# A change to a kernel

A Trainium2 kernel in raw Bass. Each change is traced through the code before it is run; then its result is given, and at the end why.

## The inputs

From the reference program:

~~~python
D_MODEL = 1024
BATCH = 1
SEQ = 512
DEPTH = 2
N_A_LAYERS = DEPTH // 2
N_B_LAYERS = DEPTH - N_A_LAYERS
SSM_GROUP = 16
SSM_GROUPS = D_MODEL // SSM_GROUP
SSM_STATE = 64
SSM_CHUNK = 128
DT_MIN = 1e-3
DT_MAX = 1e-1
HEAD_DIM = 64
N_HEADS = D_MODEL // HEAD_DIM
N_KV_HEADS = N_HEADS // 4
GQA_GROUP = N_HEADS // N_KV_HEADS
WINDOW = 128
ATTN_BLOCK = 128
ROPE_THETA = 500000.0
ROT_DIM = HEAD_DIM // 4
D_FF = 4 * D_MODEL
PLE_DIM = 256
RMS_EPS = 1e-6
NEG_INF = -1e30
RET_HEADS = 8
RET_DK = 64
RET_DV = 128
RET_CHUNK = 128
CONV_W = 1024
CONV_K = 3
MLA_HEADS = 8
MLA_NOPE = 128
MLA_ROPE = 64
MLA_DV = 128
Q_LORA = 384
KV_LORA = 256
ROPE_BASE = 10000.0
EPS = 1e-6
N_EVEN = (DEPTH + 1) // 2
N_ODD = DEPTH // 2
RET_QK = RET_HEADS * RET_DK
RET_V = RET_HEADS * RET_DV
EVEN_SPLITS = (RET_QK, RET_QK, RET_V, RET_V, CONV_W, CONV_W, CONV_W, CONV_W)
EVEN_IN = sum(EVEN_SPLITS)
EVEN_MIX = RET_V + CONV_W
MLA_QK = MLA_NOPE + MLA_ROPE
MLA_V = MLA_HEADS * MLA_DV
def setup_inputs(seed=0):
    out = dict(first_inputs(seed))
    for name, value in second_inputs(seed + 1).items():
        if name != "x":
            out[name + "_2"] = value
    return out
def setup_inputs(seed=0):
    import zlib
    import numpy as np
    out = dict(_drawn_inputs(seed))
    spreads = {}
    factors = {'norm_mix': 3.442,
     'ssm_lambda_re': 8.0,
     'kv_norm': 5.161,
     'attn_sinks': 3.323,
     'norm_ple': 8.0,
     'post_norm_2': 2.852,
     'even_conv_b_2': 8.0,
     'ret_gn_2': 5.016,
     'q_a_norm_2': 8.0,
     'kv_a_norm_2': 4.708}
    for name, (base, spread) in spreads.items():
        noise = np.random.default_rng([zlib.crc32(name.encode()), seed]).standard_normal(out[name].shape)
        drawn = base * np.exp(spread * noise) if base else spread * noise
        out[name] = __import__('jax').numpy.asarray(drawn.astype(out[name].dtype))
    for name, factor in factors.items():
        out[name] = (out[name] * factor).astype(out[name].dtype)
    return out
~~~

## The kernel

This version passes the check below. Parts that the changes do not touch are left out, as marked.

~~~python
from contextlib import ExitStack
import numpy as np
import concourse.bass as bass
from concourse import mybir
F32 = mybir.dt.float32
FR = mybir.dt.float32r
I32 = mybir.dt.int32
ALU = mybir.AluOpType
ACT = mybir.ActivationFunctionType
AX_X = mybir.AxisListType.X
P = 128
TOK = 512
D = 1024
KT = D // P
# ... lines 15 to 19 left out
GR, GH, NST = 64, 16, 64
ST = P // GH
# ... lines 22 to 27 left out
HD, NKV, GQA, WIN = 64, 4, 4, 128
NB = TOK // P
RH, RDK = 8, 64
MH, MN, MR = 8, 128, 64
QL, KL = 384, 256
RING = 4
SLOTS = 4
SLOTS1 = 6
LEAD = RING - 1
HIDDEN = ("BC", "AC")
# ... lines 38 to 46 left out
S0, SEG0, OUT0, NSTR, SEGS = {}, {}, {}, {}, {}
_s = _g = _o = 0
for _name, _n, _k in PHASES:
    S0[_name], SEG0[_name], OUT0[_name], NSTR[_name], SEGS[_name] = _s, _g, _o, _n, _k
    _s, _g, _o = _s + _n, _g + _n * _k, _o + N_OUT.get(_name, _n * _k)
NS = _s
assert NS % RING == 0
XT = {}
_x = 0
for _name, _n in [("p0", 2), ("y", 8), ("mlp0", 8), ("hid0_0", 8), ("hid0_1", 8), ("hid0_2", 8), ("hid0_3", 8), ("gate0", 8),
                  ("kvq", 16), ("o", 8), ("p1", 2), ("mlp1", 8), ("hid1_0", 8), ("hid1_1", 8), ("hid1_2", 8), ("hid1_3", 8),
                  ("gate1", 8), ("even", 8), ("conv", 8), ("ret", 8), ("odd", 8), ("lat", 5), ("oo", 8)]:
    XT[_name] = _x
# ... lines 60 to 66 stand in the diff
NCC = _c
GC = {}
_c = 0
for _name, _n in [("mix1", 8), ("kvn", 8), ("mlp0", 8), ("mlp1", 8), ("ple0", 8), ("ple1", 8), ("fin", 8), ("pre0", 8), ("pre1", 8),
                  ("post0", 8), ("post1", 8), ("gn", 8), ("qa", 3), ("kva", 2), ("cw", 24), ("cb", 8), ("sink", 16)]:
    GC[_name] = slice(_c, _c + _n)
    _c += _n
# ... lines 74 to 82 left out
        self.eng, self.sem, self.n, self.at = eng, sem, 0, None
    def now(self):
        return self.n if self.at is None else self.n + self.at[0] * self.at[1]
    def link(self, ins):
        ins.then_inc(self.sem, 1)
        self.n += 1
        self.eng.wait_ge(self.sem, self.now())
    def each(self, i, per):
        self.at, self.first = (i, per), self.n
# ... lines 92 to 94 left out
def program(nc, a):
    with ExitStack() as top:
        def sem(name):
            return top.enter_context(nc.semaphore(name))
        def area(stack, name, shape, dt=F32):
            return stack.enter_context(nc.sbuf_tensor(name, shape, dt))
        ps = top.enter_context(nc.psum_tensor("ps", [P, 8, 512], F32))
        NRM, SX, SY, SZ = 4, 5, 6, 7
        QB = (SZ, NRM)
        raw = area(top, "raw", [P, RING, D])
        cst = area(top, "cst", [P, NCC])
# ... lines 106 to 143 left out
        with ExitStack() as p0:
            X = {"P": tuple(area(p0, "P" + part, [P, 2, TOK], FR) for part in "hl")}
        h = area(main, "h", [P, KT, TOK])
        rcos = area(main, "rcos", [P, TOK])
        rsin = area(main, "rsin", [P, TOK])
        ev = area(main, "ev", [P, 2, TOK])
        sg = area(main, "sg", [P, TOK])
        sq = area(main, "sq", [P, TOK])
        acc = area(main, "acc", [P, TOK])
# ... lines 153 to 155 left out
        def pair(stack, name, tiles=KT):
            X[name] = (area(stack, name + "h", [P, tiles, TOK], FR), area(stack, name + "l", [P, tiles, TOK], FR))
        pair(main, "A")
        with ExitStack() as st:
# ... lines 160 to 163 left out
            with ExitStack() as st2:
                q1 = area(st2, "q1", [P, 8, TOK])
                k1 = area(st2, "k1", [P, 2, TOK + P])
                kv1 = area(st2, "kv1", [P, 4, TOK])
                v1 = area(st2, "v1", [P, NB, 256])
                rope1 = area(st2, "rope1", [P, 2, TOK])
# ... lines 170 to 172 left out
            with ExitStack() as st2:
                q2 = area(st2, "q2", [P, 4, TOK])
                k2 = area(st2, "k2", [P, 4, TOK])
                v2 = area(st2, "v2", [P, NB, D])
                sgr = area(st2, "sgr", [P, KT, TOK])
                cu = area(st2, "cu", [P, TOK + 2])
                cy = area(st2, "cy", [P, TOK])
# ... lines 180 to 190 stand in the diff
            qr = area(st, "qr", [P, 4, TOK])
            krz = area(st, "krz", [P, 2, TOK])
            kr = krz[:, 0, :]
# ... lines 194 to 196 left out
            with ExitStack() as st2:
# ... lines 198 to 205 left out
        evac = sem("evac")
# ... lines 207 to 212 left out
        sq_made = sem("sq_made")
        hsq_made = sem("hsq_made")
        nrm_ps = sem("nrm_ps")
# ... lines 216 to 222 stand in the diff
        dve_ch, act_ch = sem("dve_ch"), sem("act_ch")
        in_cst, in_lam, in_bc, in_x, in_d = sem("in_cst"), sem("in_lam"), sem("in_bc"), sem("in_x"), sem("in_d")
        in_h, in_p, in_pos = sem("in_h"), sem("in_p"), sem("in_pos")
        in_a1, in_rt, in_cm = sem("in_a1"), sem("in_rt"), sem("in_cm")
        fin, out_sem = sem("fin"), sem("out_sem")
        tabs, ang, sq_x, ss_x, ss_ps, std_x, u_ready = (sem(n) for n in ("tabs", "ang", "sq_x", "ss_x", "ss_ps", "std_x", "u_ready"))
# ... lines 229 to 235 left out
        sc_ps, sc_out, p_ready, pt_ps, pt_ready, o_ps, o_out = (sem(n) for n in ("sc_ps", "sc_out", "p_ready", "pt_ps", "pt_ready", "o_ps", "o_out"))
# ... lines 237 to 239 left out
        def C(name):
            return cst[:, CC[name]]
        def gain(name, m):
            return gp[:, GC[name].start + m:GC[name].start + m + 1]
# ... lines 244 to 246 left out
        PAIRS = U1 // 2
        U3 = MH * NB
        MSCALE = float(MN + MR) ** -0.5
# ... lines 250 to 287 left out
        MX, NG, SUM, RC = range(4)
# ... lines 289 to 293 left out
        def _(sp):
            sp.dma_start(lam[:, :, :], a["lam"]).then_inc(in_lam, 16)
            sp.dma_start(cst[:, :], a["cst"]).then_inc(in_cst, 16)
            sp.dma_start(gp[:, :], a["gp"]).then_inc(in_cst, 16)
            sp.dma_start(bB[:, :, :], a["bc"][:, 0:2, :]).then_inc(in_bc, 16)
            sp.dma_start(u[:, :, :], a["xch"]).then_inc(in_x, 16)
            sp.dma_start(gch[:, :], a["gch"]).then_inc(in_d, 16)
            sp.dma_start(blk[:, :], a["blk"]).then_inc(in_d, 16)
            sp.dma_start(bC[:, :, :], a["bc"][:, 2:4, :]).then_inc(in_bc, 16)
            sp.dma_start(d16[:, :, :], a["d16"]).then_inc(in_d, 16)
            for r in range(RING):
                sp.dma_start(raw[:, r, :], a["w"][r, :, :]).then_inc(raw_in[r], 16)
            def change_over(dst, src, done):
                for b in range(2):
                    sp.dma_start(dst[64 * b:64 * b + 64, :], src[64 - 64 * b:128 - 64 * b, :]).then_inc(done, 16)
            for sl in range(NSL):
                sp.wait_ge(v_sb, sl + 1)
                if sl:
                    sp.wait_ge(z_ready, sl)
                change_over(vsw, vsb, vp)
                if sl == NSL - 2:
                    sp.wait_ge(e_ready, NSL)
                    sp.dma_start(p_raw, a["p"][0, :, :, :]).then_inc(in_p, 16)
                sp.wait_ge(z_ready, sl + 1)
                if sl:
                    sp.wait_ge(s_ready, sl)
                change_over(zsw, z2, zp)
            toeplitz(sp, 1, range(ST))
            sp.wait_ge(s_ready, NSL)
            sp.dma_start(rcos[:, :].bitcast(I32), a["pos"].partition_broadcast(P)).then_inc(in_pos, 16)
            def next_strip(i, r):
                sp.wait_ge(lo_ready, RING * i + (r - RING + 1))
                sp.dma_start(raw[:, r, :], a["w"][RING * i + r, :, :]).then_inc(raw_in[r], 16)
            for r in range(RING):
                next_strip(1, r)
            sp.wait_ge(y_ps, NSL)
# ... lines 330 to 338 stand in the diff
                sp.wait_ge(fin, m + 1)
                sp.dma_start(a["out"][m, :, :], h[:, m, :]).then_inc(out_sem, 16)
            sp.wait_ge(out_sem, 16 * KT)
        @block.gpsimd
        def _(pool):
# ... lines 344 to 353 left out
                nc.gpsimd.tensor_tensor(X["P"][1][:, k, :], p_raw[:, k, :], X["P"][0][:, k, :].bitcast(F32), ALU.subtract).then_inc(x_lo, 1)
# ... lines 355 to 360 left out
        def _(act):
# ... lines 362 to 419 left out
            for sl in range(NSL):
# ... lines 421 to 432 left out
                nc.scalar.copy(vsb[:, :], ps[:, SX, :]).then_inc(v_sb, 1)
# ... lines 434 to 443 left out
            def gelu(half):
                pair, b = half // 2, half % 2
                act.wait_ge(y_ps, half + 1)
# ... lines 447 to 468 left out
            ahead("proj0", 0)
            ahead("proj0", 1)
# ... lines 471 to 477 stand in the diff
                ahead("glu", 2 * m + 1)
                o = OUT0["glu"] + 2 * m
# ... lines 480 to 482 left out
                high("A", m, h[:, m, :], gain("mlp0", m))
                answer(nc.scalar.activation(sq[:, :], h[:, m, :], ACT.Square))
            def mlp(layer):
                root(D)
                for kind, c in (("up", 0), ("up", 1), ("down", 0), ("up", 2), ("down", 1), ("up", 3), ("down", 2), ("down", 3)):
                    name = f"{kind}{layer}_{c}"
                    if kind == "up":
                        dst = X[HIDDEN[layer][c % 2]][0]
                        with act.Fori(0, 8 // RING) as i:
                            for j in range(RING):
                                ahead_loop(name, i, j)
                                act.wait_ge(evac, OUT0[name] + RING * i + j + 1)
                                nc.scalar.activation(sg[:, :], ev[:, 0, :], ACT.Square)
                                nc.scalar.activation(dst[:, RING * i + j, :], ev[:, 0, :], ACT.Square).then_inc(x_hi, 1)
# ... lines 497 to 501 left out
                    else:
                        for m in range(KT):
                            ahead(name, m)
                            act.wait_ge(evac, OUT0[name] + m + 1)
                            high("B", m, h[:, m, :], gain(f"ple{layer}", m))
                            answer(nc.scalar.activation(sq[:, :], h[:, m, :], ACT.Square))
            def gate(layer):
                ahead(f"gate{layer}", 0)
                root(D)
                for m in range(KT):
# ... lines 512 to 515 left out
                    act.wait_ge(evac, OUT0[f"gate{layer}"] + m + 1)
# ... lines 517 to 546 left out
            def exp1(pair):
                asked()
                for un in (2 * pair, 2 * pair + 1):
                    for n in range(2):
                        last = nc.scalar.activation(sm1[:, un % SLOTS1, n, :], sm1[:, un % SLOTS1, n, :], ACT.Exp, bias=stats(un, NG)[:, n:n + 1],
                                                    scale=float(HD) ** -0.5, accum_out=stats(un, SUM)[:, n:n + 1])
# ... lines 553 to 588 left out
            E0 = OUT0["even"]
# ... lines 590 to 667 left out
            def exp3(un):
                n, q0 = (un % NB + 1) * P, 8 * (un % SLOTS)
                asked()
                answer(nc.scalar.activation(sm3[:, un % SLOTS, 0:n], sm3[:, un % SLOTS, 0:n], ACT.Exp, bias=cols[:, q0 + 1:q0 + 2],
                                            scale=MSCALE, accum_out=cols[:, q0 + 2:q0 + 3]))
# ... lines 673 to 696 left out
        def _(pe):
# ... lines 698 to 704 left out
            def short_strip(name, l, per, k_tiles, x, xt, x0=0, banks=None):
                slot = (S0[name] + l) % RING
                pe.wait_ge(lo_ready, S0[name] + l + 1)
                for q in range(per):
                    o = OUT0[name] + per * l + q
                    bank = o % RING if banks is None else banks[q]
# ... lines 711 to 724 left out
                        last = nc.tensor.transpose(ps[:, 2 + half, g * P:(g + 1) * P], E[:, sl % 2, 4 * half + g, :], C("ident"))
# ... lines 726 to 748 left out
            def outputs_of(pair):
# ... lines 750 to 754 left out
                for g in range(SG):
                    half = 2 * pair + g // 4
# ... lines 757 to 772 left out
                    last = nc.tensor.transpose(ps[:, SY + t // 4, t % 4 * P:(t % 4 + 1) * P], yt[:, pair % 2, t, :, :].rearrange("p g h -> p (g h)"), C("ident"))
# ... lines 774 to 784 left out
            def strip(name, l, j, x, xt, step=1, each=None):
                slot, bank = (S0[name] + j) % RING, (OUT0[name] + j) % RING
# ... lines 787 to 795 left out
            def first_strips(name, n, x, xt, step=1, each=None):
                pe.wait_ge(lo_ready, S0[name] + n)
                pe.wait_ge(evac, OUT0[name] + n - RING)
# ... lines 799 to 806 left out
            def strip_part(name, l, part, x, bank=NRM, ahead=0):
                slot = (S0[name] + l) % RING
                if part == 0:
                    pe.wait_ge(lo_ready, S0[name] + l + 1)
                    pe.wait_ge(evac, OUT0[name] + l - ahead)
# ... lines 812 to 817 left out
                last = nc.tensor.matmul(ps[:, NRM, :], C("ones"), squares[k % 2][:, :], start=(k == 0), stop=(k == KT - 1))
# ... lines 819 to 829 left out
            def norm(src=None, bank=NRM):
                nrm[0] += 1
                pe.wait_ge(ssq_ready, nrm[0])
                nc.tensor.matmul(ps[:, bank, :], C("ones"), acc[:, :] if src is None else src, start=True, stop=True).then_inc(nrm_ps, 1)
            def mlp(layer):
                for kind, c in (("up", 0), ("up", 1), ("down", 0), ("up", 2), ("down", 1), ("up", 3), ("down", 2), ("down", 3)):
                    if kind == "up":
                        strips(f"up{layer}_{c}", MLP_IN[layer], XT[f"mlp{layer}"], between=None if c else norm)
# ... lines 838 to 845 stand in the diff
                return last
            short_strip("proj0", 1, 4, 2, "P", XT["p0"])
            strips("glu", "B", XT["y"], n=16)
            mlp(0)
            first_strips("kv", 3, "A", XT["kvq"])
# ... lines 851 to 872 stand in the diff
                if pair:
                    pe.wait_ge(sc_out, pair)
                for k in range(2):
                    n = pair % 2 * 2 + k
                    for b in range(2):
                        r = slice(64 * b, 64 * b + 64)
                        last = nc.tensor.matmul(ps[:, b, k * 256:(k + 1) * 256], q1[r, m, n * P:(n + 1) * P],
                                                k1[r, m // 4, n * P:(n + 2) * P], start=True, stop=True)
                last.then_inc(sc_ps, 1)
            def values1(pair):
# ... lines 883 to 888 left out
                for k in range(2):
                    n = pair % 2 * 2 + k
                    for kb in range(2):
                        if n + kb == 0:
                            continue
                        for b in range(2):
                            v = v1[:, n + kb - 1, m // 4 * P + 64 * b:m // 4 * P + 64 * b + 64]
                            last = nc.tensor.matmul(ps[64 * b:64 * b + 64, SX + m % 2, n * P:(n + 1) * P], v,
# ... lines 897 to 899 left out
            for half in range(2):
                for part in range(2):
                    query_half(1, half, part)
# ... lines 903 to 918 stand in the diff
                if pair:
                    pe.wait_ge(pt_ready, 2 * pair)
                for un in (2 * pair, 2 * pair + 1):
                    for k in range(4):
                        last = nc.tensor.transpose(ps[:, 2 + un % 2, k * P:(k + 1) * P], sm1[:, un % SLOTS1, k // 2, k % 2 * P:(k % 2 + 1) * P], C("ident"))
                    last.then_inc(pt_ps, 1)
# ... lines 925 to 931 left out
            def even(l):
                strip("even", l, l, "C", XT["even"])
            first_strips("even", 3, "C", XT["even"])
            nrm[0] += 1
            norm(acc2)
            nc.tensor.matmul(ps[:, SX, :], C("ones"), acc[:, :], start=True, stop=True).then_inc(nrm_ps, 1)
            for l in range(3, 8):
# ... lines 939 to 947 stand in the diff
                        pe.wait_ge(vt_done, 2 + m - 1)
                    transposes(ev[:, (m - 1) % 2, :], SZ).then_inc(vt_ps, 1)
            pe.wait_ge(evac, OUT0["even"] + 16)
            pe.wait_ge(vt_done, 2 + 7)
            transposes(ev[:, 1, :], SZ).then_inc(vt_ps, 1)
            with pe.Fori(0, 8 // RING) as i:
                for j in range(RING):
                    strip("even", 16 + RING * i + j, 16 + j, "C", XT["even"])
            pe.wait_ge(rope_done, 18)
            pe.wait_ge(vt_done, 10)
            def ret_scores(jp):
# ... lines 959 to 961 left out
                transposes(k2[:, jp, :], SX).then_inc(rk_ps, 1)
# ... lines 963 to 1001 left out
            with pe.Fori(0, 2) as i:
                for j in range(8):
                    slot, bank = (S0["eout"] + j) % RING, (OUT0["eout"] + j // 2) % RING
                    pe.wait_ge(lo_ready, S0["eout"] + j + 1 + 8 * i)
                    if j % 2 == 0:
                        pe.wait_ge(evac, OUT0["eout"] + j // 2 - RING + 1 + 4 * i)
                    x, xt = ("A", XT["conv"]) if j % 2 == 0 else ("C", XT["ret"])
                    for k in range(KT):
                        if j < 2:
                            pe.wait_ge(x_lo, xt + k + 1)
                        last = product(slot, k, bank, X[x][0][:, k, :], X[x][1][:, k, :], j % 2 == 0 and k == 0, j % 2 == 1 and k == KT - 1)
                    last.then_inc(seg_done, 1)
            norm()
            first_strips("odd", 2, "A", XT["odd"], each=add_squares)
            for l in range(2, NSTR["odd"]):
# ... lines 1017 to 1023 stand in the diff
            norm()
            for l in range(NSTR["kvb"]):
                short_strip("kvb", l, 4, 2, "L", XT["lat"], 3)
# ... lines 1027 to 1033 stand in the diff
                    pe.wait_ge(vt_done, 10 + m - 1)
                else:
                    pe.wait_ge(vt_done, 10)
                transposes(sm3[:, m % SLOTS, :], (SZ, NRM)[m % 2]).then_inc(vt_ps, 1)
            pe.wait_ge(evac, OUT0["mgate"])
            def scores3(un):
                hh, n = un // NB, un % NB
                pe.wait_ge(rope_done, 19 + hh // 2 + 1)
                if un >= 2:
                    pe.wait_ge(sc_out, PAIRS + un - 1)
                keys, qs = (n + 1) * P, slice(n * P, (n + 1) * P)
                nc.tensor.matmul(ps[:, un % 2, 0:keys], qn[:, hh, qs], kn[:, hh, 0:keys], start=True, stop=False)
                nc.tensor.matmul(ps[:, un % 2, 0:keys], qr[:, hh // 2, qs], krz[:, hh % 2, 0:keys], start=False, stop=True).then_inc(sc_ps, 1)
# ... lines 1047 to 1059 left out
            for un in range(U3):
# ... lines 1061 to 1066 left out
                transposes(sm3[:, un % SLOTS, :], 2 + un % 2, un % NB + 1).then_inc(pt_ps, 1)
# ... lines 1068 to 1073 left out
        def _(dve):
# ... lines 1075 to 1126 left out
            while m < ST:
                ab_r, ab_i = (over(pw[:, m, :], 1, m) for pw in (pwr, pwi))
                s1, s2 = (bt[:, k * 256:k * 256 + GR * m].rearrange("p (r g) -> p r g", r=m) for k in range(2))
                cmul(pwr[:, m + 1:2 * m + 1, :], pwi[:, m + 1:2 * m + 1, :], pwr[:, 1:m + 1, :], pwi[:, 1:m + 1, :], ab_r, ab_i, s1, s2)
                m *= 2
            s1, s2 = (bt[:, k * 512:k * 512 + GR * ST].rearrange("p (r g) -> p r g", r=ST) for k in range(2))
# ... lines 1133 to 1196 left out
            for sl in range(NSL):
                if sl in (NSL // 2, NSL - 1):
                    b = int(sl == NSL - 1)
                    dve.wait_ge(k_out, b + 1)
                    V.tensor_tensor(kst[0:GH, b, :, :], kst[0:GH, b, :, :], skip[:, b, :, :], ALU.add).then_inc(kst_ready, 1)
# ... lines 1202 to 1215 left out
            def bank(name, o):
                return ps[:, (OUT0[name] + o) % RING, :]
            def low(dst, m, src, g=None):
                xs[0] += 1
                dve.wait_ge(x_hi, xs[0])
                hi, lo = X[dst][0][:, m, :].bitcast(F32), X[dst][1][:, m, :]
                if g is None:
                    V.tensor_tensor(lo, src, hi, ALU.subtract).then_inc(x_lo, 1)
                else:
                    V.scalar_tensor_tensor(lo, src, g, hi, ALU.mult, ALU.subtract).then_inc(x_lo, 1)
            adds = [0]
            def start_sum():
                V.memset(acc[:, :], 0.0).then_inc(acc_add, 1)
                adds[0] += 1
            def add_square(last):
                dve.wait_ge(acc_add, adds[0])
                V.tensor_tensor(acc[:, :], acc[:, :], sq[:, :], ALU.add).then_inc(ssq_ready if last else acc_add, 1)
                adds[0] += not last
            def root(dst=rstd):
                nrm[0] += 1
                dve.wait_ge(nrm_std, nrm[0])
                ch.link(V.reciprocal(dst[:, :], std[:, :]))
# ... lines 1238 to 1244 stand in the diff
                V.tensor_tensor(dst, s1, s2, ALU.add).then_inc(rope_done, 1)
            def feature_lows(pair):
# ... lines 1247 to 1259 left out
            for m in range(4):
                out_ready("proj0", m)
                V.tensor_copy(ple[:, m, :], ps[:, (0, 1, NRM, SX)[m], :]).then_inc(evac, 1)
            feature_lows(3)
            for m in range(4, KT):
                out_ready("proj0", m)
                V.tensor_copy(ple[:, m, :], bank("proj0", m)).then_inc(evac, 1)
# ... lines 1267 to 1273 left out
            for m in range(KT + 1):
# ... lines 1275 to 1280 left out
                if m < KT:
                    answered()
                    out_ready("glu", 2 * m + 1)
                    V.tensor_tensor(ev[:, 0, :], bank("glu", 2 * m + 1), sg[:, :], ALU.mult).then_inc(evac, 2)
# ... lines 1285 to 1288 left out
            def mlp(layer):
                root()
                for kind, c in (("up", 0), ("up", 1), ("down", 0), ("up", 2), ("down", 1), ("up", 3), ("down", 2), ("down", 3)):
# ... lines 1292 to 1308 left out
                    else:
                        dve.wait_ge(evac, OUT0[name])
                        start_sum()
                        for m in range(KT):
                            out_ready(name, m)
                            V.tensor_tensor(h[:, m, :], bank(name, m), h[:, m, :], ALU.add).then_inc(evac, 1)
                            dve.wait_ge(evac, OUT0[name] + m + 1)
# ... lines 1316 to 1318 left out
            def gate(layer):
# ... lines 1320 to 1322 left out
                    ch.link(V.tensor_tensor(finpre, gp[:, GC["fin"]], gp[:, GC["pre0"]], ALU.mult))
# ... lines 1324 to 1336 left out
                for m in range(KT + 1):
# ... lines 1338 to 1341 left out
                    if m < KT:
                        answered()
                        ch.link(V.tensor_tensor(ev[:, 1, :], sg[:, :], ple[:, m, :], ALU.mult))
                        ask(V.tensor_tensor(h[:, m, :], h[:, m, :], ev[:, 1, :], ALU.add))
                        dve.wait_ge(to_act, asks[0])
            mlp(0)
            gate(0)
            for m in range(KT):
# ... lines 1350 to 1355 stand in the diff
            scaled("q", 0, q1[:, 0, :])
            dve.wait_ge(evac, OUT0["q"] + 1)
# ... lines 1358 to 1367 stand in the diff
                V.tensor_scalar(sm1[:, s0:s0 + 2, :, 256], over(gp[:, g0:g0 + 2], 2, 2), float(HD) ** 0.5, None, ALU.mult)
                dve.wait_ge(sc_ps, pair + 1)
                V.tensor_tensor(sm1[:, s0:s0 + 2, :, 0:256], ps[:, 0:2, :].rearrange("p b (n k) -> p b n k", n=2), over(msk, 1, 2), ALU.add).then_inc(sc_out, 1)
                dve.wait_ge(sc_out, pair + 1)
                ch.link(V.tensor_reduce(pair_stats(pair, MX), sm1[:, s0:s0 + 2, :, :], AX_X, ALU.max))
                ask(V.tensor_scalar(pair_stats(pair, NG), pair_stats(pair, MX), -float(HD) ** -0.5, None, ALU.mult))
# ... lines 1374 to 1383 left out
            masked_max(0)
            dve.wait_ge(evac, OUT0["q"] + 2)
            rotate_q(1)
            masked_max(1)
            for pair in range(PAIRS):
                m = (pair + 3) // 2
# ... lines 1390 to 1403 stand in the diff
            dve.wait_ge(in_p, 48)
            for k in range(2):
                low("C", k, (sq, acc)[k][:, :])
            dve.wait_ge(x_lo, xs[0])
            start_sum()
            for m in range(KT):
                out_ready("wo", m)
                V.tensor_tensor(h[:, m, :], bank("wo", m), h[:, m, :], ALU.add).then_inc(evac, 1)
                dve.wait_ge(evac, OUT0["wo"] + m + 1)
# ... lines 1413 to 1415 left out
            for o in range(8):
                out_ready("proj1", o)
                V.tensor_copy(ple[:, o, :], bank("proj1", o)).then_inc(evac, 1)
# ... lines 1419 to 1421 left out
            for m in range(KT):
                dve.wait_ge(hsq_made, m + 1)
                ch.link(V.tensor_tensor(acc[:, :], acc[:, :], hsq[:, m, :], ALU.add))
            V.scalar_tensor_tensor(acc2, acc[:, :], EPS, acc2, ALU.mult, ALU.add).then_inc(ssq_ready, 2)
            root()
            nrm[0] += 1
            for o in range(8):
                scaled("even", o, (q2 if o < 4 else k2)[:, o % 4, :])
                if o == 3:
                    dve.wait_ge(nrm_std, nrm[0])
                    ch.link(V.reciprocal(sgr[:, KT - 1, :], sq[:, :]))
            for m in range(KT):
                last = V.scalar_tensor_tensor(h[:, m, :], h[:, m, :], gain("fin", m), sgr[:, KT - 1, :], ALU.mult, ALU.mult)
            ch.link(last)
            V.memset(cu[:, 0:2], 0.0)
            for m in range(8):
                if m >= 2:
                    dve.wait_ge(vt_ps, 2 + m - 1)
                scaled("even", 8 + m, ev[:, m % 2, :])
# ... lines 1441 to 1447 stand in the diff
                    dve.wait_ge(vt_ps, 2 + 7 + m)
                else:
                    dve.wait_ge(silu_done, m - 1)
                scaled("even", 16 + m, ev[:, m % 2, :])
            dve.wait_ge(silu_done, 8)
            E0 = OUT0["even"]
            dve.wait_ge(in_rt, 32)
            def by_chunk(x):
                return x.rearrange("p (n k) -> p n k", n=NB)
            def masked_scores(jp, b):
# ... lines 1458 to 1460 left out
                V.tensor_tensor(by_chunk(ev[:, 1, :]), by_chunk(ps[:, (SZ, SY)[b], :]), over(rmask[:, hh, :], 1, NB), ALU.mult).then_inc(rs_sb, 1)
# ... lines 1462 to 1481 left out
            def head_out(jp, b):
# ... lines 1483 to 1487 left out
                V.scalar_tensor_tensor(sgr[:, hh, :], std[:, :], gain("gn", hh), sgr[:, hh, :], ALU.mult, ALU.mult).then_inc(r_out, 1)
# ... lines 1489 to 1518 left out
            def post(name, buf, g, ends):
                start_sum()
                for m in range(KT):
                    out_ready(name, m, ends)
                    V.tensor_copy(buf[:, m, :], bank(name, m)).then_inc(evac, 1)
# ... lines 1524 to 1526 left out
                for m in range(KT + 1):
                    if m < KT:
                        if m >= 2 and name == "eout":
                            dve.wait_ge(to_act, asks[0] - 1)
                        elif m >= 2:
                            dve.wait_ge(fin, m - 1)
# ... lines 1533 to 1536 left out
                        else:
                            last.then_inc(fin, 1)
# ... lines 1539 to 1543 left out
            scaled("odd", 0, kr)
            start_sum()
            for m in range(5):
                scaled("odd", 1 + m, kn[:, m, :])
                answered()
                add_square(m in (2, 4))
# ... lines 1550 to 1556 stand in the diff
                        V.memset(krz[z, b, :], 0.0)
                        last = V.tensor_tensor(krz[r, b, :], ev[r, 0, :], ev[r, 1, :], ALU.add)
                    last.then_inc(rope_done, 1)
# ... lines 1560 to 1562 left out
            dve.wait_ge(rope_done, 19)
# ... lines 1564 to 1568 left out
            for l in range(NSTR["kvb"]):
                for q in range(4):
                    o = 4 * l + q
                    if o < 8:
                        scaled("kvb", o, kn[:, o, :], by=sq)
                    else:
# ... lines 1575 to 1581 stand in the diff
            dve.wait_ge(in_cm, 16)
            def masked_max3(un):
                n, q0 = (un % NB + 1) * P, 8 * (un % SLOTS)
                dve.wait_ge(sc_ps, PAIRS + un + 1)
                V.tensor_tensor(sm3[:, un % SLOTS, 0:n], ps[:, un % 2, 0:n], cm[:, TOK - n:TOK], ALU.add).then_inc(sc_out, 1)
                dve.wait_ge(sc_out, PAIRS + un + 1)
# ... lines 1588 to 1594 left out
            def gated(hh):
                dve.wait_ge(o_ps, KT + hh + 1)
                dve.wait_ge(silu_done, 8 + hh + 1)
                V.tensor_tensor(sg[:, :], ps[:, SX + hh % 2, :], sg3[:, hh, :], ALU.mult).then_inc(o_out, 1)
            masked_max3(0)
            masked_max3(1)
            for un in range(U3):
                if un + 2 < U3:
                    if un + 2 >= SLOTS:
                        dve.wait_ge(pt_ps, U1 + un + 3 - SLOTS)
# ... lines 1605 to 1614 left out
            low("C", MH - 1, sg[:, :])
            post("oout", ybuf3, "post1", 1)
            assert xs[0] == XT["oo"] + 8
        return nc
def constants():
    f = np.float32
# ... lines 1621 to 1633 stand in the diff
    cst[:, CC["nsgn"]] = -cst[:, CC["sgn"]]
    cst[:, CC["turn"]] = 2 * PI_IN * cst[:, CC["sgn"]]
    cst[:, CC["chunk"]] = np.arange(NC)[None, :]
    inv = (f(10000.0) ** (-np.arange(0, MR, 2, dtype=f) / f(MR))).astype(f)
    cst[:, CC["inv"]] = inv[np.arange(P) % 32][:, None]
    lg = np.log1p(-np.exp2(-5.0 - np.arange(RH)))
# ... lines 1640 to 1644 left out
    rmask = np.where(rel[:, None, :] >= 0, np.exp(lg[None, :, None] * np.maximum(rel, 0)[:, None, :]), 0.0) * RDK ** -0.5
    xi = np.stack([np.exp(lg[2 * j + (k >= 64)][:, None] * (k[None, :] + 1.0)) for j in range(4)], 1)
    inv1 = (f(500000.0) ** (-np.arange(0, 16, 2, dtype=f) / f(16))).astype(f)
    ang = (np.arange(TOK, dtype=f)[None, :] * inv1[:, None]).astype(f)
    rope1 = np.zeros((P, 2, TOK), f)
# ... lines 1650 to 1656 stand in the diff
    cm = np.zeros((P, TOK), f)
    cm[:, TOK - P:] = np.where(k[None, :] <= k[:, None], 0.0, NEG)
    blk = (k[:, None] // GH == k[None, :] // GH).astype(f)
    diag = np.tile(np.repeat(np.eye(GH, dtype=f), GR // 2, 1), (1, 2))
    return {"cst": cst, "rmask": rmask.astype(f), "xi": xi.astype(f), "rope1": rope1, "msk1": np.stack([first, gen, gen], 1).astype(f),
# ... lines 1662 to 1667 left out
def layouts(v):
# ... lines 1669 to 1687 left out
    kr = oi[:, QL + KL:QL + KL + MR]
# ... lines 1689 to 1731 left out
~~~

## The check

Each version is built for the chip and then run in the instruction-level simulator with its race detector on. The run must end, and the outputs must be finite and agree with the reference within bounds. A version can fail by a data race, a semaphore race, a deadlock, NaN or inf, wrong values, a read of memory that it has not written, or a refusal by the build. The simulator fills memory that was never written with NaN and refuses most reads of bytes that still belong to an earlier tile. The race detector takes semaphore waits and drains, with what follows from them, as order. Queue order serves between TensorE's matmuls and transposes, except in the row-tile case below; on another engine it does not order a compute instruction's write after an earlier compute instruction's read, whatever the distance. It also counts as data races, when nothing orders them, two engines on one PSUM bank and 32-partition quadrant, reads included; two matmuls from different row tiles of one tiling mode into one bank and quadrant; and two Pool instructions in which different Q7 cores both read or both write the same 16 partitions, the cores being counted from each operand's start partition. A wait on an engine's compute instruction covers its earlier compute instructions. Most reads of SBUF or PSUM bytes last written under another tensor's name are refused, padding included.

## Change 1, to the kernel above

~~~diff
--- before.py
+++ after.py
@@ -60,7 +60,7 @@
     _x += _n
 CC = {}
 _c = 0
-for _name, _n in [("ident", P), ("perm1", P), ("perm2", P), ("ones", P),
+for _name, _n in [("ident", P), ("perm2", P), ("ones", P), ("half", 1),
                   ("eps", 1), ("halfpi", 1), ("sgn", 1), ("nsgn", 1), ("turn", 1), ("inv", 1), ("gam", 4), ("zeta", RH), ("chunk", NC)]:
     CC[_name] = slice(_c, _c + _n)
     _c += _n
@@ -180,11 +180,14 @@
             with ExitStack() as st2:
                 ybuf = area(st2, "ybuf", [P, KT, TOK])
         with ExitStack() as st2:
-            for k in ("C",):
-                area(st2, "pad_c", [P, 2 * KT * TOK])
+            area(st2, "pad_c", [P, 2 * KT * TOK])
             area(st2, "pad_b", [P, 3 * KT * TOK + 1048])
             rmask = area(st2, "rmask", [P, RH, P])
             xi = area(st2, "xi", [P, 4, P])
+        with ExitStack() as st2:
+            area(st2, "pad_c2", [P, 2 * KT * TOK])
+            area(st2, "pad_b2", [P, 3 * KT * TOK + 1048])
+            part = area(st2, "part", [P, 2, TOK])
         with ExitStack() as st:
             qn = area(st, "qn", [P, MH, TOK])
             kn = area(st, "kn", [P, MH, TOK])
@@ -216,7 +219,9 @@
         nrm_std = sem("nrm_std")
         acc_add = sem("acc_add")
         rope_ps = sem("rope_ps")
+        part_zero = sem("part_zero")
         rope_done = sem("rope_done")
+        part_in = [sem("part_in0"), sem("part_in1")]
         vt_ps = sem("vt_ps")
         vt_done = sem("vt_done")
         silu_done = sem("silu_done")
@@ -330,9 +335,46 @@
             sp.dma_start(h[:, KT // 2:KT, :], a["xfm"][:, KT // 2:KT, :]).then_inc(in_h, 16)
             sp.wait_ge(seg_done, SEG0["glu"])
             sp.dma_start(h[:, 0:KT // 2, :], a["xfm"][:, 0:KT // 2, :]).then_inc(in_h, 16)
-            sp.dma_start(rmask[:, :, :], a["rmask"]).then_inc(in_rt, 16)
-            sp.dma_start(xi[:, :, :], a["xi"]).then_inc(in_rt, 16)
-            with sp.Fori(2, NS // RING) as i:
+            def swap(n, src, d, made):
+                sp.wait_ge(evac, made)
+                if n >= 2:
+                    sp.wait_ge(rope_done, n - 1)
+                for b in (0, 64):
+                    for lo, hi in ((b, b + d), (b + d, b)):
+                        sp.dma_start(part[lo:lo + d, n % 2, :], src[hi:hi + d, :]).then_inc(part_in[n % 2], 16)
+            def swaps_behind(t):
+                if 0 <= t - S0["kv"] < 2:
+                    j = t - S0["kv"]
+                    if j == 0:
+                        sp.wait_ge(part_zero, 1)
+                    swap(j, kv1[:, j, :], 8, OUT0["kv"] + j + 1)
+                elif 0 <= t - S0["q"] < KT:
+                    m = t - S0["q"]
+                    swap(2 + m, q1[:, m, :], 8, OUT0["q"] + m + 1)
+                elif 0 <= t - S0["even"] < KT:
+                    m = t - S0["even"]
+                    swap(10 + m, (q2 if m < 4 else k2)[:, m % 4, :], 32, OUT0["even"] + m + 1)
+                    if m == KT - 1:
+                        sp.wait_ge(rope_done, 18)
+                        sp.dma_start(rmask[:, :, :], a["rmask"]).then_inc(in_rt, 16)
+                        sp.dma_start(xi[:, :, :], a["xi"]).then_inc(in_rt, 16)
+            LAG = RING + LEAD
+            def single_strips(first, last):
+                for i in range(first, last):
+                    for r in range(RING):
+                        next_strip(i, r)
+                        swaps_behind(RING * i + r - LAG)
+            Q0, Q1 = (S0["kv"] + LAG) // RING, -(-(S0["q"] + KT + LAG) // RING)
+            E0, E1 = (S0["even"] + LAG) // RING, -(-(S0["even"] + KT + LAG) // RING)
+            with sp.Fori(2, Q0) as i:
+                for r in range(RING):
+                    next_strip(i, r)
+            single_strips(Q0, Q1)
+            with sp.Fori(Q1, E0) as i:
+                for r in range(RING):
+                    next_strip(i, r)
+            single_strips(E0, E1)
+            with sp.Fori(E1, NS // RING) as i:
                 for r in range(RING):
                     next_strip(i, r)
             for m in range(KT):
@@ -471,7 +513,7 @@
             feature_highs(3)
             asked()
             ch.link(nc.scalar.activation(rcos[:, :], rsin[:, :], ACT.Abs))
-            nc.scalar.activation(rsin[:, :], rsin[:, :], ACT.Sin)
+            nc.scalar.activation(rsin[:, :], rsin[:, :], ACT.Sin, scale=C("half"))
             answer(nc.scalar.activation(rcos[:, :], rcos[:, :], ACT.Sin, bias=C("halfpi"), scale=-1.0))
             for m in range(KT):
                 ahead("glu", 2 * m)
@@ -838,8 +880,8 @@
                     else:
                         strips(f"down{layer}_{c}", HIDDEN[layer][c % 2], XT[f"hid{layer}_{c}"])
                 strips(f"gate{layer}", "B", XT[f"gate{layer}"], between=norm)
-            def partners(n, perm, src, bank):
-                nc.tensor.matmul(ps[:, bank, :], C(perm), src, start=True, stop=True).then_inc(rope_ps, 1)
+            def partners(src, bank):
+                nc.tensor.matmul(ps[:, bank, :], C("perm2"), src, start=True, stop=True).then_inc(rope_ps, 1)
             def transposes(src, bank, n=NB):
                 for k in range(n):
                     last = nc.tensor.transpose(ps[:, bank, k * P:(k + 1) * P], src[:, k * P:(k + 1) * P], C("ident"))
@@ -851,22 +893,14 @@
             norm()
             strip("kv", 3, 3, "A", XT["kvq"])
             strip("q", 0, 0, "C", XT["kvq"] + 8)
-            pe.wait_ge(evac, OUT0["q"] + 1)
-            partners(0, "perm1", kv1[:, 0, :], SX)
-            partners(1, "perm1", kv1[:, 1, :], SY)
             for j in range(2):
+                pe.wait_ge(evac, OUT0["kv"] + 2 + j + 1)
                 if j:
                     pe.wait_ge(vt_done, j)
                 transposes(kv1[:, 2 + j, :], NRM).then_inc(vt_ps, 1)
-            partners(2, "perm1", q1[:, 0, :], SZ)
             pe.wait_ge(vt_done, 2)
             def query_half(m, half, part):
-                if 2 * half + part == 0 and m >= 2:
-                    pe.wait_ge(rope_done, 3 + m - 2)
                 strip_part("q", m, 2 * half + part, "C", QB[m % 2], 1)
-            def query_partners(m):
-                pe.wait_ge(evac, OUT0["q"] + m + 1)
-                partners(2 + m, "perm1", q1[:, m, :], QB[m % 2])
             def scores1(pair):
                 m = pair // 2
                 pe.wait_ge(rope_done, 3 + m)
@@ -903,16 +937,15 @@
             scores1(0)
             for part in range(2):
                 query_half(2, 0, part)
-            query_partners(1)
             scores1(1)
             for pair in range(PAIRS):
                 m, half = 2 + (pair + 1) // 2, (pair + 1) % 2
-                if pair + 2 < PAIRS:
+                if pair % 2 == 1 and pair + 2 < PAIRS:
                     scores1(pair + 2)
                 if m < KT:
                     query_half(m, half, 0)
-                if pair % 2 == 1 and m <= KT:
-                    query_partners(m - 1)
+                if pair % 2 == 0 and pair + 2 < PAIRS:
+                    scores1(pair + 2)
                 if pair:
                     values1(pair - 1)
                 pe.wait_ge(p_ready, 2 * pair + 2)
@@ -939,9 +972,6 @@
                 even(l)
             for m in range(8):
                 even(8 + m)
-                if m >= 2:
-                    pe.wait_ge(rope_done, 10 + m - 1)
-                partners(10 + m, "perm2", (q2 if m < 4 else k2)[:, m % 4, :], SX + m % 2)
                 if m:
                     pe.wait_ge(evac, OUT0["even"] + 8 + m)
                     if m > 1:
@@ -1017,7 +1047,7 @@
                 strip("odd", l, l, "A", XT["odd"])
                 if l == 2:
                     pe.wait_ge(evac, OUT0["odd"] + 1)
-                    partners(18, "perm2", kr, SX)
+                    partners(kr, SX)
             norm()
             for l in range(NSTR["qb"]):
                 short_strip("qb", l, 2, 3, "L", XT["lat"])
@@ -1027,7 +1057,7 @@
                 pe.wait_ge(evac, OUT0["kvb"])
                 if l >= 2:
                     pe.wait_ge(rope_done, 18 + l)
-                partners(19 + l, "perm2", qr[:, l, :], SX + l % 2)
+                partners(qr[:, l, :], SX + l % 2)
             for m in range(8):
                 pe.wait_ge(evac, OUT0["kvb"] + 8 + m + 1)
                 if m >= 2:
@@ -1238,7 +1268,12 @@
             def scaled(name, o, dst, ends=1, at=None, by=None):
                 out_ready(name, o, ends)
                 V.tensor_tensor(dst, bank(name, o) if at is None else ps[:, at, :], (rstd if by is None else by)[:, :], ALU.mult).then_inc(evac, 1)
-            def rotate(n, src, dst, part_bank, cos, sin, s1, s2):
+            def rotate(n, src, dst, cos, sin, s1, s2):
+                V.tensor_tensor(s1, src, cos, ALU.mult)
+                dve.wait_ge(part_in[n % 2], 64 * (n // 2 + 1))
+                ch.link(V.tensor_tensor(s2, part[:, n % 2, :], sin, ALU.mult))
+                V.tensor_tensor(dst, s1, s2, ALU.add).then_inc(rope_done, 1)
+            def rotate_by(n, src, dst, part_bank, cos, sin, s1, s2):
                 V.tensor_tensor(s1, src, cos, ALU.mult)
                 dve.wait_ge(rope_ps, n + 1)
                 ch.link(V.tensor_tensor(s2, part_bank, sin, ALU.mult))
@@ -1350,6 +1385,7 @@
                 low("C", m, h[:, m, :], gain("mix1", m))
             root()
             dve.wait_ge(seg_done, SEG0["kv"])
+            V.memset(part[:, :, :], 0.0).then_inc(part_zero, 1)
             V.memset(k1[:, :, 0:P], 0.0)
             for o in range(4):
                 scaled("kv", o, kv1[:, o, :])
@@ -1358,10 +1394,10 @@
             dve.wait_ge(in_a1, 32)
             rc, rs = rope1[:, 0, :], rope1[:, 1, :]
             for j in range(2):
-                rotate(j, kv1[:, j, :], k1[:, j, P:], ps[:, SX + j, :], rc, rs, ev[:, 0, :], ev[:, 1, :])
+                rotate(j, kv1[:, j, :], k1[:, j, P:], rc, rs, ev[:, 0, :], ev[:, 1, :])
                 dve.wait_ge(rope_done, j + 1)
             def rotate_q(m):
-                rotate(2 + m, q1[:, m, :], q1[:, m, :], ps[:, QB[m % 2], :], rc, rs, ev[:, 0, :], ev[:, 1, :])
+                rotate(2 + m, q1[:, m, :], q1[:, m, :], rc, rs, ev[:, 0, :], ev[:, 1, :])
             def masked_max(pair):
                 s0, g0 = 2 * pair % SLOTS1, GC["sink"].start + pair // 2 * 2
                 msk = msk1[:, 0:2, :] if pair % 2 == 0 else msk1[:, 1:3, :]
@@ -1390,14 +1426,14 @@
                 if pair % 2 == 1 and m < KT:
                     scaled("q", m, q1[:, m, :], at=QB[m % 2])
                 reciprocals(pair)
+                if pair + 2 < PAIRS:
+                    if pair:
+                        dve.wait_ge(pt_ps, 2 * pair)
+                    masked_max(pair + 2)
                 if pair % 2 == 1 and m < KT:
                     dve.wait_ge(rope_done, 2 + m)
                     dve.wait_ge(evac, OUT0["q"] + m + 1)
                     rotate_q(m)
-                if pair + 2 < PAIRS:
-                    if pair:
-                        dve.wait_ge(pt_ps, 2 * pair)
-                    masked_max(pair + 2)
                 if pair % 2 == 1 and pair >= 3:
                     low("A", m - 3, ps[:, SX + (m - 3) % 2, :])
             low("A", KT - 1, ps[:, SX + (KT - 1) % 2, :])
@@ -1441,7 +1477,7 @@
                 qk = (q2 if m < 4 else k2)[:, m % 4, :]
                 if m == 0:
                     dve.wait_ge(evac, OUT0["even"] + 8)
-                rotate(10 + m, qk, qk, ps[:, SX + m % 2, :], rcos[:, :], rsin[:, :], acc[:, :], cy[:, :])
+                rotate(10 + m, qk, qk, rcos[:, :], rsin[:, :], acc[:, :], cy[:, :])
                 dve.wait_ge(rope_done, 10 + m + 1)
             for m in range(8):
                 if m < 2:
@@ -1550,7 +1586,7 @@
                 low("L", m, kn[:, m, :], gain("qa", m) if m < 3 else gain("kva", m - 3))
                 if m == 1:
                     V.tensor_tensor(ev[:, 0, :], kr[:, :], rcos[:, :], ALU.mult)
-                    dve.wait_ge(rope_ps, 19)
+                    dve.wait_ge(rope_ps, 1)
                     ch.link(V.tensor_tensor(ev[:, 1, :], ps[:, SX, :], rsin[:, :], ALU.mult))
                     for b in range(2):
                         r, z = slice(64 * b, 64 * b + 64), slice(64 - 64 * b, 128 - 64 * b)
@@ -1575,7 +1611,7 @@
                         if o >= 8 + SLOTS:
                             dve.wait_ge(vt_ps, 10 + o - 8 - SLOTS + 1)
                         scaled("kvb", o, sm3[:, o % SLOTS, :], by=sq)
-                rotate(19 + l, qr[:, l, :], qr[:, l, :], ps[:, SX + l % 2, :], rcos[:, :], rsin[:, :], ev[:, 0, :], ev[:, 1, :])
+                rotate_by(1 + l, qr[:, l, :], qr[:, l, :], ps[:, SX + l % 2, :], rcos[:, :], rsin[:, :], ev[:, 0, :], ev[:, 1, :])
                 dve.wait_ge(rope_done, 20 + l)
             dve.wait_ge(evac, OUT0["mgate"])
             dve.wait_ge(vt_ps, 18)
@@ -1621,13 +1657,12 @@
     cst = np.zeros((P, NCC), f)
     cst[:, CC["ident"]] = np.eye(P)
     cst[:, CC["ones"]] = 1.0
-    m1, m2 = (np.zeros((P, P), f) for _ in range(2))
+    m2 = np.zeros((P, P), f)
     for b in (0, 64):
-        for d in range(8):
-            m1[b + d + 8, b + d], m1[b + d, b + d + 8] = -1.0, 1.0
         for d in range(32):
-            m2[b + d + 32, b + d], m2[b + d, b + d + 32] = -1.0, 1.0
-    cst[:, CC["perm1"]], cst[:, CC["perm2"]] = m1, m2
+            m2[b + d + 32, b + d], m2[b + d, b + d + 32] = 1.0, 1.0
+    cst[:, CC["perm2"]] = m2
+    cst[:, CC["half"]] = np.where(np.arange(P) % 64 < 32, -1.0, 1.0)[:, None]
     cst[:, CC["eps"]] = EPS
     cst[:, CC["halfpi"]] = np.pi / 2
     cst[:, CC["sgn"]] = np.where(np.arange(P) < 64, 1.0, -1.0)[:, None]
@@ -1650,7 +1685,7 @@
     rope1[:, 0] = 1.0
     for b in (0, 64):
         for q in (0, 8):
-            rope1[b + q:b + q + 8, 0], rope1[b + q:b + q + 8, 1] = np.cos(ang), np.sin(ang)
+            rope1[b + q:b + q + 8, 0], rope1[b + q:b + q + 8, 1] = np.cos(ang), (1.0 if q else -1.0) * np.sin(ang)
     kj, qi = np.arange(256)[None, :], k[:, None] + P
     band = (kj <= qi) & (qi - kj < WIN)
     gen, first = np.where(band, 0.0, NEG), np.where(band & (kj >= P), 0.0, NEG)
~~~

### Trace

1. Hunks in order.
- `CC`: "perm1" goes (128 columns), "half" comes (1 column).
- Areas: `part` [P, 2, 512] behind two pads; the `pad_c` loop is flattened.
- Semaphores: `part_zero` and `part_in[0..1]`.
- SP: the rmask/xi loads move behind `rope_done` 18. `swap` DMAs are added, and the strip loop is split into loops and `single_strips`.
- ACT: `rsin` takes `scale=C("half")`.
- PE: `partners` loses its arguments. The kv, q and even partner matmuls go, with their waits; `scores1(pair + 2)` moves by parity; kv transposes gain an evac wait; kr and qr keep perm2.
- DVE: `rotate` reads `part`, and `rotate_by` keeps the old form. There is a memset of `part`, `masked_max` moves before `rotate_q`, and the `rope_ps` counts are renumbered.
- Constants: perm2 becomes unsigned, with signs in "half" and `rope1`.

2. Signs. Old `m2[b + d + 32, b + d] = -1.0` gave out[p] = -src[p+32] on lower rows. Now out[p] = src[p+32], and sin(-angle) = -sin(angle) because "half" is -1 where p % 64 < 32. Upper rows stay +1. `rope1` gets -sin for q = 0 and +sin for q = 8, as m1 had. Every printed use of `rsin` (even, kr, qr) goes with an unsigned partner. "half" is a [P,1] operand, which the Trainium skill's ScalarE page allows as a scale. Values agree.

3. Does `part` overlay live data? The two pads have the same sizes as `pad_c` and `pad_b`, so `part` starts where `rmask` starts. Both are 1024 floats per partition (2*512 and 8*128), so it covers rmask exactly and no byte of xi. The earlier version filled rmask at glu time and kept it until retention, so later layer-0 phases did not write there. The memset follows `dve.wait_ge(seg_done, SEG0["kv"])` and covers all of `part` under its own name. The 8-row swaps leave zeros elsewhere, so `part * sin` stays finite. rmask is rewritten after `rope_done` 18, when every read of `part` is finished. This closes.

4. Are slot reuse and counts of `part` ordered? Swap n issues 4 DMAs, 64 on `part_in[n % 2]`. Rotate n waits 64*(n//2+1): n=0 gives 64, n=10 gives 384, n=17 gives 576, all of that parity's DMAs through n. Swap n waits `rope_done >= n - 1`, so rotate n-2 has finished reading that half and passed its wait. No later DMA on that semaphore can fill an earlier count. The first two swaps come behind `part_zero`. In-place `qk` is written after `part_in`, so the DMA has read it. Each source is behind `evac`. No race here.

5. PE score order. At pair=0, `scores1(2)` needs `rope_done` 4, and `rotate_q(1)` runs before the DVE loop. At pair=1, PE issues `scores1(3)` early and DVE does `masked_max(3)` before `rotate_q(2)`. At pair=2, PE does the first part of the second half of q strip 3, `query_half(3, 1, 0)`, and then `scores1(4)`, which needs `rope_done` 5, given by `rotate_q(2)` at DVE pair=1. This is consistent. The dropped `rope_done` wait in `query_half` guarded partner reads from QB. What remains is reuse after strip m-2, and `strip_part` with ahead=1 waits `evac >= OUT0 + m - 1`, which covers it. The transposes into NRM now wait on the evac of kv outputs, which follow `root()`, so the norm in NRM has been read.

6. The SP stream, with a lag. `LAG = RING + LEAD` = 7. In `single_strips`, strip s = RING*i + r is loaded first, then `swaps_behind(s - 7)` runs. When SP handles t, strips through t+7 are issued and strip t+8 is not.

7. Kv and q trips. For q strip m, t = S0["q"]+m and strips to S0["q"]+m+7 are issued. The swap waits for evac of q output m (strip m) and `rope_done >= m + 1`, which is the rotation of q m-2. For m=3 that is `rope_done` 4, rotation of q 1, done before the pair loop. Neither needs an unloaded strip.

8. Even swaps, m = 0..7, n = 10+m. With t = S0["even"]+m, strips through S0["even"]+m+7 are issued. The wait `rope_done >= 9 + m` needs rotation of even m-2. On DVE each trip does `scaled("even", 8 + m, ev[:, m % 2, :])` and then `rotate(10 + m, ...)` inside one `for m in range(8)`. So rotation of m-2 needs even strip 8+m-2 = m+6. That is within m+7, so the swaps fit, with one strip to spare.

9. Does the extra wait after the last swap also fit? At m = 7 the code adds `sp.wait_ge(rope_done, 18)`. Increments by then are 2 for kv, 8 for q and 8 for even, so 18 needs rotation n=17, the DVE trip m=7. Before it on DVE's queue stands `scaled("even", 15, ...)`, whose `out_ready` needs strip S0["even"]+15. At this point s = S0["even"]+14 is the last strip issued, by step 6. Strip 15 would be issued only by the next `next_strip`, behind the wait.

10. Follow the cycle.
- SP waits for `rope_done` 18 and has not loaded even strip 15.
- PE at `even(8 + 7)` waits for that strip's `lo_ready`, and its conversion needs the raw load.
- DVE waits at `scaled("even", 15)` for the product, before `rotate(17)`.
- `rope_done` therefore stays at 17.
The last increment of `rope_done` before kr is rotate 17 itself, so nothing else can lift it. Printed loads of `a["w"]` are SP's alone. Alignment of S0["even"] to RING does not matter: when strip 15 lies in the same group, it is still the next r; otherwise it is in the next group. Moving the two loads directly ahead of the pending swap would not be an accident of scheduling either: SP blocks in program order.

11. Remaining places. `partners(kr, SX)` is the first use of `rope_ps`, and DVE waits 1. `rotate_by(1 + l)` waits l+2, matching kr plus l+1 partners. `rope_done` stays 18, 19 and 20+l. These close, although they are never reached.

12. Weighing. The `part` overlay, semaphore counts, signs and score order hold. The wait on `rope_done` 18 is one strip too early: it needs even strip 15 while only strip 14 has been requested. The cycle is the same on every schedule, and no earlier fault was found. The forecast is a deadlock in the even projection.

Verdict before the run: it deadlocks (chance of passing: 4 in 100).

### Result

The version deadlocked.

~~~text
DeadlockException: Deadlock detected!
simulate(): machine quiescent with 17 timeline(s) still parked — deadlock:
  Core 0: SP waits for DVE, DVE waits for PE, PE waits for ACT, ACT waits for SP.
  The program has branches, so an instruction said to be still to come may never run.
  Core 0: SP is stuck at I-405 (DMACopy, kernel.py:359): rope_done (Sem121) is 16 and must be >= 18. DVE I-12835 (TensorTensor, kernel.py:1275) would add 1, but comes 4 instructions after I-12829, where DVE is stuck; 6 more instructions would add to it.
  Core 0: DVE is stuck at I-12829 (EventSem
~~~

## Trying a fix

Step 9 found the SP wait `rope_done` >= 18 in front of strip loads its increments need. The message's 16 means rotate 16 is pending, ACT likely wanting strip even+15 ahead of use. A repair needs strips through even+18 requested first. The DVE part is cut.

~~~diff
--- before.py
+++ after.py
@@ -355,8 +355,4 @@
                     m = t - S0["even"]
                     swap(10 + m, (q2 if m < 4 else k2)[:, m % 4, :], 32, OUT0["even"] + m + 1)
-                    if m == KT - 1:
-                        sp.wait_ge(rope_done, 18)
-                        sp.dma_start(rmask[:, :, :], a["rmask"]).then_inc(in_rt, 16)
-                        sp.dma_start(xi[:, :, :], a["xi"]).then_inc(in_rt, 16)
             LAG = RING + LEAD
             def single_strips(first, last):
@@ -366,5 +362,5 @@
                         swaps_behind(RING * i + r - LAG)
             Q0, Q1 = (S0["kv"] + LAG) // RING, -(-(S0["q"] + KT + LAG) // RING)
-            E0, E1 = (S0["even"] + LAG) // RING, -(-(S0["even"] + KT + LAG) // RING)
+            E0, E1 = (S0["even"] + LAG) // RING, -(-(S0["even"] + KT + RING + LAG) // RING)
             with sp.Fori(2, Q0) as i:
                 for r in range(RING):
@@ -375,4 +371,7 @@
                     next_strip(i, r)
             single_strips(E0, E1)
+            sp.wait_ge(rope_done, 18)
+            sp.dma_start(rmask[:, :, :], a["rmask"]).then_inc(in_rt, 16)
+            sp.dma_start(xi[:, :, :], a["xi"]).then_inc(in_rt, 16)
             with sp.Fori(E1, NS // RING) as i:
                 for r in range(RING):
~~~

The last strip requested before the wait is now between even+18 and even+21, so strip 15 and a lead of three are covered. Those loads need conversions only through even+17, before DVE asks for `in_rt` 32 behind output 23. The tables still land after rotation 17. The left-out ACT order and a race or wrong value hidden by the deadlock remain the risks. Chance of passing: 82 in 100.

The patched version passed the check.

The pass confirms the cycle is gone and the values agree; a chip was not tried. Moving the wait behind longer single strips cures the fault, keeps every swap, and asks for the tables four to seven strips later: the last strip requested before the wait was even+14 and is now between even+18 and even+21. "needs strips through even+18" is unproven: strip 18 allows for a lead of three after output 15, a guess at left-out ACT lines. "Step 9 found" holds for the wait's place; step 9 put the missing rotation at 17.

## Why change 1 failed

The deciding rule, from the code and the message: a wait in SP's program blocks every later load on its queue, so a count may be awaited there only when the strips behind its increments, with the converter's look-ahead, are already requested.

Before the change, the `rmask` and `xi` loads stood ahead of the strip loop with no wait on a rotation. A chip would hang too: the Trainium skill lists unsatisfiable semaphore waits as a cause of hangs.

The trace in hindsight. The forecast of a deadlock was right. Step 9 decided it: the wait for 18 precedes the request for even strip 15.

Step 10 is false at "`rope_done` therefore stays at 17": the message gives 16. Its "DVE waits at `scaled("even", 15)`" is false too, since that line comes after rotation 16 on DVE's queue; DVE was still in the trip of even m = 6. Its "PE at `even(8 + 7)` waits" is also false: what DVE's trip 6 needs from PE comes before `even(8 + 7)`.

Step 8 is false at "with one strip to spare": strip 14 had been requested, yet the rotation of even m = 6 did not finish. Step 12's "one strip too early" has the same fault; two strips is likely, as the ACT lines are left out.

The other recounted numbers hold. The patched version's pass settles the kr and qr counts of step 11, which the first run never reached.

To carry over. When a wait is added to a queue that also feeds strip loads, count which strip each awaited increment needs, including the converter's look-ahead, and compare it with the last strip requested before the wait.
